# A change to a kernel

A Trainium2 kernel in Tile. Each change is traced through the code before it is run; then its result is given, and at the end why.

## The inputs

From the reference program:

~~~python
D_MODEL = 2048
BATCH = 1
SEQ = 512
DEPTH = 1
MIX_WIDTH = D_MODEL
CONV_WIDTH = MIX_WIDTH // 2
CONV_GROUP = 128
CONV_KSIZE = 3
HEAD_DIM = 128
N_HEADS = (MIX_WIDTH - CONV_WIDTH) // HEAD_DIM
N_KV = 2
GROUP_R = N_HEADS // N_KV
ATTN_WIDTH = N_HEADS * HEAD_DIM
KV_WIDTH = N_KV * HEAD_DIM
CMP_BLOCK = 32
CMP_STRIDE = 16
CMP_HIDDEN = 2 * HEAD_DIM
SEL_BLOCK = 64
SEL_TOP_N = 16
WINDOW = 512
Q_BLOCK = 128
ROPE_THETA = 10000.0
D_FF = -(-8 * D_MODEL // (3 * 256)) * 256
IN_WIDTH = 3 * CONV_WIDTH + ATTN_WIDTH + 6 * KV_WIDTH + 3 * N_HEADS
EPS = 1e-6
NEG_INF = -1e30
FORCE_BONUS = 1e4
kernel_name = 'hymba_conv_nsa_adaln_block'
_drawn_inputs = setup_inputs
def setup_inputs(seed: int = 0) -> dict:
    key = jax.random.key(seed)
    ks = jax.random.split(key, 24)
    f32 = jnp.float32
    L = DEPTH
    def nrm(k, shape, s):
        return jax.random.normal(k, shape, f32) * s
    def gain(k, shape):
        return 1.0 + 0.02 * jax.random.normal(k, shape, f32)
    return {
        'x': nrm(ks[0], (BATCH, SEQ, D_MODEL), 1.0),
        'c': nrm(ks[1], (BATCH, D_MODEL), 1.0),
        'positions': jnp.broadcast_to(jnp.arange(SEQ, dtype=jnp.int32), (BATCH, SEQ)),
        'ada_w': nrm(ks[2], (L, D_MODEL, 6 * D_MODEL), 0.5 * D_MODEL ** -0.5),
        'ada_b': nrm(ks[3], (L, 6 * D_MODEL), 0.01),
        'norm_mix': gain(ks[4], (L, D_MODEL)),
        'norm_ffn': gain(ks[5], (L, D_MODEL)),
        'w_in': nrm(ks[6], (L, D_MODEL, IN_WIDTH), D_MODEL ** -0.5),
        'conv_w': nrm(ks[7], (L, CONV_KSIZE, CONV_WIDTH), CONV_KSIZE ** -0.5),
        'cmp_pe_k': nrm(ks[8], (L, CMP_BLOCK, HEAD_DIM), 0.1),
        'cmp_k_w1': nrm(ks[9], (L, CMP_BLOCK, HEAD_DIM, CMP_HIDDEN), (CMP_BLOCK * HEAD_DIM) ** -0.5),
        'cmp_k_b1': nrm(ks[10], (L, CMP_HIDDEN), 0.01),
        'cmp_k_w2': nrm(ks[11], (L, CMP_HIDDEN, HEAD_DIM), CMP_HIDDEN ** -0.5),
        'cmp_pe_v': nrm(ks[12], (L, CMP_BLOCK, HEAD_DIM), 0.1),
        'cmp_v_w1': nrm(ks[13], (L, CMP_BLOCK, HEAD_DIM, CMP_HIDDEN), (CMP_BLOCK * HEAD_DIM) ** -0.5),
        'cmp_v_b1': nrm(ks[14], (L, CMP_HIDDEN), 0.01),
        'cmp_v_w2': nrm(ks[15], (L, CMP_HIDDEN, HEAD_DIM), CMP_HIDDEN ** -0.5),
        'q_norm': gain(ks[16], (L, HEAD_DIM)),
        'k_norm': gain(ks[17], (L, 3, HEAD_DIM)),
        'out_norm_conv': gain(ks[18], (L, CONV_WIDTH)),
        'out_norm_attn': gain(ks[19], (L, ATTN_WIDTH)),
        'w_out': nrm(ks[20], (L, MIX_WIDTH, D_MODEL), MIX_WIDTH ** -0.5),
        'ffn_w1': nrm(ks[21], (L, D_MODEL, D_FF), D_MODEL ** -0.5),
        'ffn_w3': nrm(ks[22], (L, D_MODEL, D_FF), D_MODEL ** -0.5),
        'ffn_w2': nrm(ks[23], (L, D_FF, D_MODEL), D_FF ** -0.5),
    }
def setup_inputs(seed=0):
    import zlib
    import numpy as np
    out = dict(_drawn_inputs(seed))
    spreads = {}
    factors = {'ada_b': 3.836,
     'norm_mix': 7.184,
     'norm_ffn': 8.0,
     'cmp_pe_k': 8.0,
     'cmp_k_b1': 8.0,
     'cmp_pe_v': 3.921,
     'cmp_v_b1': 64.0,
     'q_norm': 8.0,
     'k_norm': 8.0,
     'out_norm_conv': 24.874,
     'out_norm_attn': 24.633}
    for name, (base, spread) in spreads.items():
        noise = np.random.default_rng([zlib.crc32(name.encode()), seed]).standard_normal(out[name].shape)
        drawn = base * np.exp(spread * noise) if base else spread * noise
        out[name] = __import__('jax').numpy.asarray(drawn.astype(out[name].dtype))
    for name, factor in factors.items():
        out[name] = (out[name] * factor).astype(out[name].dtype)
    return out
~~~

## The kernel

This version passes the check below. Parts that the changes do not touch are left out, as marked.

~~~python
from contextlib import ExitStack
from itertools import islice
import numpy as np
import concourse.bass as bass
import concourse.tile as tile
from concourse import mybir
from concourse._compat import with_exitstack
F32 = mybir.dt.float32
F32R = mybir.dt.float32r
I32 = mybir.dt.int32
AF = mybir.ActivationFunctionType
ALU = mybir.AluOpType
# ... lines 13 to 16 left out
S = 512
NT = S // P
KC = D // P
# ... lines 20 to 55 left out
def block_kernel(ctx: ExitStack, tc: tile.TileContext, a: dict, out: bass.AP):
# ... lines 57 to 65 left out
    def load_split(ring, src, ko, n, q=nc.sync):
# ... lines 67 to 71 left out
        hi = ring[1].tile([P, 1024], F32R, tag="hi", name="whi")
        lo = ring[2].tile([P, 1024], F32R, tag="lo", name="wlo")
# ... lines 74 to 79 left out
        for s, src in zip(halves, srcs):
# ... lines 81 to 83 left out
        hi = ring[1].tile([P, 1024], F32R, tag="hi", name="whi")
        lo = ring[2].tile([P, 1024], F32R, tag="lo", name="wlo")
# ... lines 86 to 89 left out
    def mm3(ps, lhs, rhs, first, last):
        nc.tensor.matmul(ps, lhs[0], rhs[1], start=first, stop=False)
        nc.tensor.matmul(ps, lhs[1], rhs[0], start=False, stop=False)
        return nc.tensor.matmul(ps, lhs[0], rhs[0], start=False, stop=last).ins
# ... lines 94 to 105 left out
        hi = act1.tile([P, S], F32R, tag="ahi", name="ahi")
        lo = act2.tile([P, S], F32R, tag="alo", name="alo")
# ... lines 108 to 118 left out
    act1_, act2_ = ExitStack(), ExitStack()
    act1 = pool("act1", KC, stack=act1_)
    act2 = pool("act2", KC, stack=act2_)
    mst = ExitStack()
    mp = pool("masks", 1, stack=mst)
    st0 = ExitStack()
# ... lines 125 to 134 left out
    for i in range(NT):
        xt = aring.tile([P, D], F32, tag="araw", name="xt")
        nc.sync.dma_start(xt, x[i * P:(i + 1) * P, :])
        xts.append(xt)
# ... lines 139 to 154 left out
    def ada(ring, width, c0, n, got, bias=False):
# ... lines 156 to 160 left out
        for k0 in range(0, KC, step):
# ... lines 162 to 164 left out
            for k in range(k0, k0 + step):
# ... lines 166 to 168 left out
                else:
                    nc.vector.scalar_tensor_tensor(acc, w, s, acc, op0=ALU.mult, op1=ALU.add)
            yield
        got.append(acc)
    def ada_cols(psum_tile, acc, which, m, k0, n):
        ps = psum_tile()
        for c in range(n):
            cs = slice(c * P, (c + 1) * P)
# ... lines 177 to 181 left out
        if m:
            g0 = at[("norm_mix", "norm_ffn")[which]] + k0
            nc.vector.scalar_tensor_tensor(d, d, 1.0, cols[:, g0:g0 + n], op0=ALU.add, op1=ALU.mult)
# ... lines 185 to 192 left out
    def ada_bcast(row, small, dst, acc):
        nc.scalar.copy(small, quarters(acc))
# ... lines 195 to 197 left out
    main = lambda: pp.tile([P, S], F32, tag="main", name="main")
    aux = lambda: pp.tile([P, S], F32, tag="aux", name="aux")
    kvp = ExitStack()
# ... lines 201 to 212 left out
    def x_turned():
        pss = [(main if c < 4 else aux)() for c in range(7)]
# ... lines 215 to 221 left out
        nc.scalar.copy(rstd, ps)
        for c in range(7):
            t = act2.tile([P, S], F32, tag="alo", name="xnT")
            nc.scalar.copy(t, pss[c])
            xnT.append(t)
        yield
        for k in range(7, KC):
# ... lines 229 to 233 left out
            xnT.append(t)
# ... lines 235 to 237 left out
    def early_loads(k):
        cs = slice(k * P, (k + 1) * P)
        for t, raw in enumerate(pre):
            for m in range(2):
                nc.sync.dma_start(raw[:, :, m, cs], ada_v[:, t * AK:(t + 1) * AK, m * D + k * P:m * D + (k + 1) * P])
    def start_steps(k0, cn):
# ... lines 244 to 256 left out
        def ones_sum(todo, last):
            with tc.issue_after(passed[-1]) if k0 in (1, 2, 4) else ExitStack():
                for r, (lhs, w) in enumerate(todo):
                    for j in range(nq):
                        nc.tensor.matmul(ps[32 * j:32 * j + 32, :P], lhs,
                                         w[:, j, :] if len(w.shape) == 3 else w[:, j * P:(j + 1) * P],
                                         start=begin and r == 0, stop=last and r == len(todo) - 1,
                                         skip_group_check=True)
        begin = True
        for k in range(0, KC, AK):
            raw = raws[k // AK] if k0 < 2 else load(k)
            if k < own:
                with tc.issue_after(lows[-1] if k0 else normed):
                    for kk in range(AK):
                        w, s = raw[:, kk, :, :] if k0 < 2 else raw[:, kk, :nq * P], cT[:, k + kk:k + kk + 1]
                        to = acc.rearrange("p (m n) -> p m n", m=2) if k0 < 2 else acc
                        if k + kk == 0:
                            nc.vector.tensor_scalar(to, w, s, None, op0=ALU.mult)
                        else:
                            nc.vector.scalar_tensor_tensor(to, w, s, to, op0=ALU.mult, op1=ALU.add)
# ... lines 277 to 288 left out
        nc.scalar.copy(asb[:m], ps[:m, :P])
        summed.append(nc.tensor.matmul(ps[:, 256:256 + nq], asb[:m], ident[:m, 0:m:32], start=True, stop=True,
                                       skip_group_check=True).ins)
        yield
        for k in range(k0, k0 + cn):
            g0, c = at["norm_mix"] + k, 256 + cn + k - k0
            nc.vector.scalar_tensor_tensor(gsc[:, 0, k:k + 1], ps[:, c:c + 1], bcol[:, KC + k:KC + k + 1],
                                           cols[:, g0:g0 + 1], op0=ALU.add, op1=ALU.mult)
# ... lines 297 to 299 left out
    at, r0 = {}, 0
    for name, n in ROWS.items():
        src = a[name].rearrange("l (k p) -> (l k) p", p=P) if name != "conv_w" else \
            a[name][0].rearrange("t (k p) -> (t k) p", p=P)
        nc.scalar.dma_start(vrow[r0:r0 + n, :], src)
        at[name] = r0
# ... lines 306 to 312 left out
    own_raw.append(load_two(ring, [w_in[P:2 * P, c0:c0 + 512] for c0 in (CKC, CKS)]))
    junk = raw_kv.rearrange("p m g s -> p (m g s)")
    h1, h2 = slice(0, D // 2), slice(D // 2, D)
# ... lines 316 to 324 left out
    for i in range(NT):
# ... lines 326 to 329 left out
        normed = nc.vector.tensor_scalar(diag[i], ident, ss, None, op0=ALU.mult).ins
# ... lines 331 to 333 left out
    with tc.issue_after(normed):
        for dst, src, n in ((cols, vrow, nrow), (bcol, brow, NB6)):
# ... lines 336 to 339 left out
    ps_kv = [main() for _ in range(4)]
# ... lines 341 to 351 left out
    def start_columns(k0, n):
        for k in range(k0, k0 + n):
            h = raw_kv[:, k // 2 % 2, k % 2, :]
            hi, lo = parts()
            if k < 4:
                rounded.append(nc.scalar.activation(hi, xnT[k], AF.Identity, scale=gsc[:, 0, k:k + 1],
                                                    bias=shf[:, 0, k:k + 1]).ins)
                nc.vector.tensor_scalar(h, xnT[k], gsc[:, 0, k:k + 1], shf[:, 0, k:k + 1], op0=ALU.mult, op1=ALU.add)
            else:
                nc.scalar.activation(h, xnT[k], AF.Identity, scale=gsc[:, 0, k:k + 1], bias=shf[:, 0, k:k + 1])
                nc.scalar.copy(hi, h)
            lows.append(nc.vector.tensor_sub(lo, h, hi.bitcast(F32)).ins)
            hT.append((hi, lo))
        if k0 == 0:
            with tc.issue_after(summed[0]), tc.issue_after(lows[-1]), tc.issue_after(rounded[0]):
                for _ in turned:
                    pass
            with tc.issue_after(lows[-1]), tc.issue_after(rounded[0]):
# ... lines 370 to 383 left out
        for kk in range(n) if k0 < 3 else ():
            for t, (f, p) in enumerate(((0, 0), (1, 0), (0, 1))):
# ... lines 386 to 398 left out
        for c0, dst, ends in ((CKS, ksv, (0, 1, 2, 4, 8, 12, 16)), (CQ, q0, (0, 1, 2, 4, 6, 10, 14, 16))):
# ... lines 400 to 409 left out
            for i in range(NT):
                ps = aux()
                tok = slice(i * P, (i + 1) * P)
                for k in ks:
                    passed.append(mm3(ps, [h[:, tok] for h in hT[k]],
                                      [t[:, (k - ks[0]) % 2, :] for t in ws[(k - ks[0]) // 2]],
                                      k == ks[0], k == ks[-1]))
                if k0 == 0:
                    nc.scalar.copy(dst[:, i, :], ps)
                else:
                    nc.vector.tensor_add(dst[:, i, :], ps, dst[:, i, :])
                if k0 == 0 and c0 == CKS and i == 0:
                    first.append(split_two(ring, own_raw[1]))
                yield
    for i, step in enumerate(PLAN):
        weave(start_columns(*step), start_steps(*PLAN[i + 1]) if i + 1 < len(PLAN) else iter(()), (0.334, 0.43, 0.28, 0.7)[min(i, 3)])
    for m in range(2):
        for g in range(NKV):
            (nc.vector.tensor_copy if g else nc.scalar.copy)(raw_kv[:, m, g, :], ps_kv[m * NKV + g])
    gl = new_acc()
    nc.scalar.copy(gl, ps_gl)
# ... lines 431 to 440 left out
    def ffn_part(ring_, width, j):
# ... lines 442 to 446 left out
        else:
            cs = slice((j - 8) * 512, (j - 7) * 512)
            yield from ada(ring_, width, 5 * D + cs.start, 512, got, bias=True)
            nc.scalar.copy(got[0][:, :P], quarters(got[0]))
# ... lines 451 to 455 left out
    def beside(work, side, n):
        due = 0.0
        for t, _ in enumerate(work):
# ... lines 459 to 463 left out
    qk = ExitStack()
# ... lines 465 to 474 left out
    rp_ = ExitStack()
    rp = pool("rope", 1, stack=rp_, side="right")
    rt = pool("ropet", 1, stack=rp_, side="right")
    ag_ = ExitStack()
# ... lines 479 to 496 left out
    nc.vector.tensor_scalar(kk_[:, 0], ang[:, 0], 1.0 / (2 * np.pi), 0.25, op0=ALU.mult, op1=ALU.add)
    nc.vector.tensor_scalar(kk_[:, 1], ang[:, 0], 1.0 / (2 * np.pi), None, op0=ALU.mult)
    nc.vector.tensor_scalar(kk_, kk_, ROUND, ROUND, op0=ALU.add, op1=ALU.subtract)
    nc.vector.tensor_copy(ang[:, 1], ang[:, 0])
    for part in (PI2_A, PI2_B, PI2_C):
        nc.vector.scalar_tensor_tensor(ang, kk_, -part, ang, op0=ALU.mult, op1=ALU.add)
    nc.vector.tensor_scalar(ang[:, 0], ang[:, 0], np.pi / 2, None, op0=ALU.add)
# ... lines 504 to 509 left out
    for name, m, t0, t1, n in (("q", 0, 0, NT, P), ("c", 1, NT, NT + 1, NP_), ("s", 2, 0, NT, P), ("w", 3, 0, NT, P)):
        f = SCALE if name == "q" else 1.0
        for h in range(2):
            d, e = slice(h * 64, h * 64 + 64), slice(64 - h * 64, 128 - h * 64)
# ... lines 514 to 520 left out
    wst = ExitStack()
    wring = pool("aring", 2, stack=wst)
    def normed_rope(src, nh, name, i, n=P):
# ... lines 524 to 533 left out
        nc.vector.tensor_mul(u, src, bc(C[name], slice(0, HD)))
        for h in range(2):
            d, e = slice(h * 64, h * 64 + 64), slice(64 - h * 64, 128 - h * 64)
# ... lines 537 to 542 left out
    def turn_q(g, i, u):
# ... lines 544 to 546 left out
        nc.scalar.copy(qT[g][:, :, i * P:(i + 1) * P], pt.rearrange("p (h t) -> p h t", h=R))
    def take_kv(b, i, src):
        turn_kv(b, i, norm_kv(b, i, src))
    def norm_kv(b, i, src):
        nc.scalar.copy(vv[b][:, i, :], src[:, NKV * HD:])
# ... lines 552 to 558 left out
    def token_block(w, c0, lhs, order, pst):
        for j in range(0, KC, 2):
            ws = load_split(ring, rows(w, order[j], 2, c0, 512), 2, 512)
            for i in range(NT):
                for kk in range(2):
                    passed.append(mm3(pst[i], lhs(order[j] + kk, i), [t[:, kk, :] for t in ws], j + kk == 0,
# ... lines 565 to 568 left out
    HS, HK = S // 2, KC // 2
    every = list(range(KC))
    cst = ExitStack()
    cpool = pool("cmp", 1, stack=cst, side="right")
    def compress():
# ... lines 574 to 590 left out
        at_m = (slice(0, NP_), slice(64, 64 + NP_))
# ... lines 592 to 602 left out
        for l in range(0, CMP_BLOCK, 4):
            if l % 8 == 0:
                bl = [blocks(m, l) for m in range(2)]
            if l == 24:
                late = [cpool.tile([P, 8, NKV, NC_], F32, tag=f"blocks{m}", name="late", bufs=2)
                        .rearrange("p l g n -> p (l g n)") for m in range(2)]
                for m, b1n in enumerate(("cmp_k_b1", "cmp_v_b1")):
                    nc.gpsimd.dma_start(late[0][at_m[m], :256], a[b1n].to_broadcast([NP_, 256]))
                cw2 = [[late[1][:, 0:P], late[1][:, P:2 * P]], [late[1][:, 2 * P:3 * P], late[0][:, 2 * P:3 * P]]]
                for m, w2n in enumerate(("cmp_k_w2", "cmp_v_w2")):
# ... lines 613 to 623 left out
            if l + 16 < CMP_BLOCK:
                vs.append(load_v(l + 16))
# ... lines 626 to 632 left out
        with tc.issue_after(passed[-1]):
# ... lines 634 to 654 left out
        with tc.issue_after(passed[-1]):
# ... lines 656 to 663 left out
        with tc.issue_after(passed[-1]):
# ... lines 665 to 684 left out
    def conv_tile(c, k):
        raw = ring[0].tile([P, 1024], F32, tag="raw", name="raw")
        hi = ring[1].tile([P, 1024], F32R, tag="hi", name="whi")
        lo = ring[2].tile([P, 1024], F32R, tag="lo", name="wlo")
        m = 2 * 3 * P
        src = w_in[k * P:(k + 2) * P, 0:3 * 1024].rearrange("(k p) (b n) -> p k b n", p=P, b=3)
# ... lines 691 to 693 left out
        nc.scalar.copy(hi[:, :m], raw[:, :m])
        return hi, lo, nc.vector.tensor_sub(lo[:, :m], raw[:, :m], hi[:, :m].bitcast(F32)).ins
    def token_blocks():
        for c0, take in ((CKW, lambda i, ps: take_kv(1, i, ps)), (CQ + 512, lambda i, ps: take_q(1, i, ps))):
            pst = [main() for _ in range(NT)]
            yield from token_block(w_in, c0, h_tok, every, pst)
            if c0 == CQ + 512:
                first_tile.append(conv_tile(0, 0))
                held = (lambda low=first_tile[0][2]: tc.issue_after(low))
            else:
                held = ExitStack
            for i, ps in enumerate(pst):
                with held() if i > 0 else ExitStack():
# ... lines 707 to 724 left out
    at_ = ExitStack()
    op = pool("oatt", 1, stack=at_)
    khi, klo = kp2 = [[op.tile([P, 2, S], F32R, name=f"k{f}{g}") for g in range(NKV)] for f in ("hi", "lo")]
    for g in range(NKV):
        for b in range(2):
            nc.scalar.copy(khi[g][:, b, :], kT[b][g])
# ... lines 731 to 736 left out
    def attention_steps():
        units = [(g, i) for g in range(NKV) for i in range(NT)]
        plan = [[] for _ in range(R * len(units) + R + 5)]
        for u, (g, i) in enumerate(units):
            o = {}
            t = R * u + 2
            plan[t - 2].append(lambda g=g, i=i, o=o: cmp_products(g, i, o))
            plan[t - 1].append(lambda g=g, i=i, o=o: cmp_scores(g, i, o))
            plan[t].append(lambda g=g, i=i, o=o: cmp_turn(g, i, o))
            plan[t + 1].append(lambda g=g, i=i, o=o: cmp_out(g, i, o))
            for h in range(R):
                s = {}
                if h % 2 == 0:
                    plan[t + h - 1].append(lambda g=g, i=i, h=h, o=o: query_parts(g, i, o, h))
                plan[t + h].append(lambda g=g, i=i, h=h, s=s, o=o: scores(g, i, h, s, o))
                plan[t + h + 1].append(lambda g=g, i=i, h=h, s=s: turn(g, i, h, s))
                plan[t + h + 2].append(lambda g=g, i=i, h=h, s=s, o=o: values(g, i, h, s, o))
            plan[t + R + 2].append(lambda g=g, i=i, o=o: head_norm(g, i, o))
            plan[t + R + 3].append(lambda g=g, i=i, o=o: head_turn(g, i, o))
# ... lines 756 to 763 left out
    def cmp_products(g, i, o):
# ... lines 765 to 769 left out
        nc.scalar.copy(o["scT"], pc[:, :P])
# ... lines 771 to 785 left out
    def cmp_turn(g, i, o):
        pt = aux()
        nc.tensor.transpose(pt[:, :P], o["sc"].rearrange("p h n -> p (h n)"), ident)
        nc.scalar.copy(o["scT"], pt[:, :P])
    def cmp_out(g, i, o):
# ... lines 791 to 793 left out
        nc.scalar.copy(o["o4"], po.rearrange("p (h d) -> p h d", h=R))
# ... lines 795 to 803 left out
    def query_parts(g, i, o, h):
        hi, lo = o["q", h // 2] = [ap_.tile([P, 2, P], F32R, tag=t, name=t) for t in ("qhi", "qlo")]
        src = qT[g][:, h:h + 2, i * P:(i + 1) * P]
        nc.scalar.copy(hi, src)
# ... lines 808 to 830 left out
    def turn(g, i, h, s):
        wide, one = both(aux, i)
        for b in range(2):
            for kb in range(i + 1):
                ks = slice(kb * P, (kb + 1) * P)
                nc.tensor.transpose(one[b][:, ks], s["p"][b][:, ks], ident)
        tw, s["pT"] = both(ptile, i)
        for w, t in zip(wide, tw):
            nc.scalar.copy(t, w)
    def values(g, i, h, s, o):
# ... lines 841 to 845 left out
        for b in range(2):
            nc.vector.scalar_tensor_tensor(o["o4"][:, h, :], po[:, b * HD:(b + 1) * HD], s["sm"][:, b:b + 1],
                                           o["o4"][:, h, :], op0=ALU.mult, op1=ALU.add)
# ... lines 849 to 856 left out
    def head_turn(g, i, o):
# ... lines 858 to 860 left out
        gain = cols[:, at["out_norm_attn"] + g * R:at["out_norm_attn"] + (g + 1) * R, None].to_broadcast([P, R, P])
        nc.vector.tensor_mul(qT[g][:, :, i * P:(i + 1) * P], pt.rearrange("p (h t) -> p h t", h=R), gain)
    YF = {}
    form = {}
    low_of = [None]
    def y_conv(j, n, h):
        return yct[:, j:j + n, h * HS:(h + 1) * HS]
    def y_att(j, n, h):
        return qT[j // R][:, j % R:j % R + n, h * HS:(h + 1) * HS]
    def y_places(f):
        YF[f] = [act1.tile([P, S], F32, tag="ahi", name=f).rearrange("p (k n) -> p k n", k=2) for _ in range(4)]
    def y_sum(f, *jjs):
        for jj in jjs:
            to = YF[f][jj]
            c0, c1, a0, a1 = [y(2 * jj, 2, h) for y in (y_conv, y_att) for h in range(2)]
            if f == "E5":
                nc.vector.tensor_sub(to, a1, c1)
            elif f == "H7":
                nc.vector.tensor_sub(to, c0, c1)
            else:
                was, y = ("E5", c0) if f == "H6" else ("H6", a0)
                nc.vector.scalar_tensor_tensor(to, YF[was][jj], -1.0, y, op0=ALU.mult, op1=ALU.subtract)
    def y_form(p, j):
        src = {2: lambda: y_att(j, 1, 0)[:, 0], 1: lambda: y_conv(j, 1, 0)[:, 0]}.get(
            p, lambda: YF[{5: "E5", 6: "H6", 3: "H3", 7: "H7", 4: "E5"}[p]][j // 2][:, j % 2])()
        t = form[p, j] = act2.tile([P, S], F32R, tag="alo", name="form")
        nc.scalar.copy(t[:, 0:HS], src)
        nc.vector.tensor_sub(t[:, HS:S], src, t[:, 0:HS].bitcast(F32))
    beside_last = {2: [(y_form, 2, 0), (y_form, 2, 1)], 4: [(y_form, 2, 2), (y_form, 2, 3), (y_places, "H7"), (y_sum, "H7", 0, 1, 2)],
                   6: [(y_form, 2, 4), (y_form, 2, 5)], 8: [(y_form, 2, 6), (y_form, 2, 7), (y_places, "E5"), (y_sum, "E5", 0, 1)],
                   10: [(y_form, 1, 0), (y_form, 1, 1)], 12: [(y_form, 1, 2), (y_form, 1, 3), (y_places, "H6"), (y_sum, "H6", 0, 1)],
                   14: [(y_form, 1, 4), (y_form, 1, 5)]}
    ybank = {}
    WB = {}
    def conv(c):
        pst = {b: main() for b in (1, 2, 0)}
        m = 2 * 3 * P
        for k in range(0, KC, 2):
# ... lines 899 to 904 left out
            if k == 10:
                with tc.issue_after(low):
                    scale_y()
            for b in (1, 2, 0):
                for kk in range(2):
                    s = slice((kk * 3 + b) * P, (kk * 3 + b + 1) * P)
                    mm3(pst[b], [hi[:, s], lo[:, s]], hT[k + kk], k + kk == 0, k + kk == KC - 1)
                yield
        cw = lambda t: cols[:, at["conv_w"] + t * 8 + c:at["conv_w"] + t * 8 + c + 1]
        u = u_
        cc = ap_.tile([P, S], F32, tag="cc", name="cc", bufs=1)
        nc.scalar.copy(cc, pst[1])
# ... lines 917 to 920 left out
        nc.vector.scalar_tensor_tensor(y, u[:, 1:S + 1], cw(1), y, op0=ALU.mult, op1=ALU.add)
        nc.vector.scalar_tensor_tensor(y, u[:, 0:S], cw(0), y, op0=ALU.mult, op1=ALU.add)
# ... lines 923 to 925 left out
        normed_later.append((c, y, sq))
    normed_later, scaled_later = [], []
    def norm_y():
        for c, y, sq in normed_later:
# ... lines 930 to 934 left out
            gain = cols[:, at["out_norm_conv"] + c:at["out_norm_conv"] + c + 1]
            scaled_later.append((y, gain, rs))
# ... lines 937 to 966 left out
            nc.scalar.activation(half[:, :P], quarters(half), AF.Copy, scale=1.0 if j > 1 else -1.0)
            row_of(gad[j], half)
        got = []
        yield from ada(places, 1024, 2 * D + 1024, 1024, got, bias=True)
        for t in range(2):
            gate_out(2 + t, got[0][:, t * 512:(t + 1) * 512])
        yield
        yield
        for j in range(2):
            got = []
            yield from ada(places, 512, 2 * D + j * 512, 512, got, bias=True)
            gate_out(j, got[0])
            yield
        yield from ffn_part(places, 512, 2)
    later = gates_beside()
    weave(beside(convs(), later, (0.3,) * 24 + (0.56,) * 120 + (1.08,)), attention_steps(), 0.59 / 3)
    for _ in later:
        pass
    def y_units():
        yield from ((p, j) for p in (2, 1, 5) for j in range(HK))
        for j in range(0, HK, 2):
            yield from ((6, j), (6, j + 1), (3, j), (3, j + 1)) if j in (0, HK - 2) else ((6, j), (3, j), (6, j + 1), (3, j + 1))
        yield from ((p, j) for p in (7, 4) for j in range(HK))
    yu = list(y_units())
    yat = {u: n for n, u in enumerate(yu)}
    def w_block(r, c, j):
        k = (r - 1) * HK + j
        return w_out[k * P:(k + 1) * P, (2 - c) * 1024:(3 - c) * 1024].rearrange("p (a b) -> p a b", a=4)
    def in_four(t):
# ... lines 996 to 1001 stand in the diff
            nc.sync.dma_start(WB[p, j], w_block(2, 1, j))
        elif p == 1:
            for q in (1, 5, 6, 4):
                WB[q, j] = in_four(WT[j])
            nc.sync.dma_start(WB[p, j], w_block(1, 1, j))
        elif p == 5 and j < 4:
# ... lines 1008 to 1023 stand in the diff
            ts = [act1.tile([P, S], F32R, tag="ahi", name="w77") for _ in range(4)]
            hi, lo = ts[0:2], ts[2:4]
# ... lines 1026 to 1039 stand in the diff
        f = form[p, j]
        fh, fl = (f[:, h + t * P:h + (t + 1) * P] for h in (0, HS))
        hi, lo = y_hl[p, j]
        for m, (l, w) in enumerate(((fh, lo[n]), (fl, hi[n]), (fh, hi[n]))):
            nc.tensor.matmul(ps, l, w, start=m == 0 and j == 0 and p in (1, 5, 2),
                             stop=m == 2 and j == HK - 1 and p in (3, 2, 4), skip_group_check=True)
    TN = [(t, n) for t in range(2) for n in range(2)]
    def y_multiply(p, j, done=None):
        if j == 0 and p in (2, 1, 5):
            ybank[{2: "z", 1: "x", 5: "y"}[p]] = [(aux if p == 1 else main)() for _ in range(4)]
        if p == 2 and j < 2:
            if j:
                for jj in range(2):
                    for t, n in TN[:3]:
                        y_mm(p, jj, t, n)
                for jj in range(2):
                    y_mm(p, jj, 1, 1)
            return
        group = {7: 2, 4: 3}.get(p, 1)
        js = [j] if j < HK - group else range(HK - group, HK) if j == HK - 1 else ()
        for t, n in TN if js else ():
            for jj in js:
                y_mm(p, jj, t, n)
            if done and j == HK - 1:
                done(t, n)
    norm_y()
    for n in range(-5, 6):
        if n + 5 < HK:
            y_load(*yu[n + 5])
        if n + 2 >= 0:
            y_split(*yu[n + 2])
        if n >= 0:
            y_multiply(*yu[n])
    y_places("H3")
    y_sum("H3", 0, 1)
    for f in ("E5", "H6", "H3"):
        y_sum(f, 2)
    y_form(1, 6)
    with tc.issue_after(low_of[-1]):
        scale_y()
    y_form(1, 7)
    for f in ("H7", "E5", "H6", "H3"):
# ... lines 1082 to 1089 left out
    hst = ExitStack()
    hp = pool("x2T", 1, stack=hst, side="right")
    x2T = hp.tile([P, KC, S], F32, name="x2T")
    gst = ExitStack()
# ... lines 1094 to 1100 left out
    ust = ExitStack()
    twos = {}
    def x2_of(r, c, t, n):
        if (r, c) == (1, 1):
            return x2T[:, 4 * t + 2 * n:4 * t + 2 * n + 2, HS:S]
        if (r, c) == (1, 2):
            return x2T[:, HK + 4 * t + 2 * n:HK + 4 * t + 2 * n + 2, HS:S]
        if (r, c) == (2, 2):
            return YF["H3"][2 * t + n]
# ... lines 1110 to 1113 left out
    def x_load(r, c):
        for t in range(2):
            if r == 2:
                twos["x", t] = t2p.tile([P, 1024], F32, tag="t2", name="x21")
                to = in_four(twos["x", t])
            else:
                k0 = (c - 1) * HK + 4 * t
                to = x2T[:, k0:k0 + 4, HS:S]
            nc.sync.dma_start(to, x_of(r, c, t).rearrange("p (a b) -> p a b", a=4))
    def x22_load(t, n):
        nc.sync.dma_start(x2_of(2, 2, t, n), x_of(2, 2, t)[:, n * 512:(n + 1) * 512].rearrange("p (a b) -> p a b", a=2))
    def x_store(r, c, t):
        i = 2 * (r - 1) + t
        for n in range(2):
            to = xd[n][:, t, :] if (r, c) == (2, 2) else \
                out[0, i * P:(i + 1) * P, (2 - c) * 1024 + n * 512:(2 - c) * 1024 + (n + 1) * 512]
            nc.gpsimd.dma_start(to.rearrange("p (a b) -> p a b", a=2), x2_of(r, c, t, n))
# ... lines 1131 to 1146 left out
    def copies(bank):
        for t in range(2):
            twos[bank, t] = t2p.tile([P, 1024], F32, tag="t2", name=f"c{bank}")
            for n in range(2):
                nc.scalar.copy(twos[bank, t][:, n * 512:(n + 1) * 512], ybank[bank][2 * t + n])
# ... lines 1152 to 1168 left out
    def turned_x2(r, c, k0, make, scaled=True):
        ps = make()
        for k in (k0, k0 + 1):
            q = k % HK
            for t in range(2):
                src = x2_of(r, c, t, q // 4)[:, q % 4 // 2, q % 2 * P:(q % 2 + 1) * P]
                o = (k - k0) * HS + t * P
# ... lines 1176 to 1180 left out
        for k in (k0, k0 + 1):
            nc.scalar.activation(x2T[:, k, (r - 1) * HS:r * HS], ps[:, (k - k0) * HS:(k - k0 + 1) * HS], AF.Identity,
                                 scale=gsc[:, 1, k:k + 1], **({"bias": shf[:, 1, k:k + 1]} if scaled else {}))
    hC = {}
    def hc(p, k):
        return hC[p][k] if p < 3 else hC[p][:, k, :]
    def first_parts(p, k0, n):
        for k in range(k0, k0 + n):
            one = act1.tile([P, S], F32R, tag="ahi", name=f"hC{p}")
            hC.setdefault(p, []).append(one)
            src = x2T[:, (p - 1) * HK + k, 0:HS]
            nc.scalar.copy(one[:, 0:HS], src)
            nc.vector.tensor_sub(one[:, HS:S], src, one[:, 0:HS].bitcast(F32))
    def sixth():
        us = {tn: two() for tn in TN}
        for t, n in TN:
            nc.vector.tensor_mul(us[t, n], pair_of(ybank["x"][2 * t + n]), gate_of(2, n))
        for t, n in TN:
            x2 = x2_of(1, 2, t, n)
            nc.vector.tensor_add(x2, x2, us[t, n])
    steps_at = {}
    def at_unit(p, j, *todo):
        steps_at.setdefault(yat[p, j], []).extend(todo)
    def w_sum(to, j, one):
        nc.vector.tensor_add(WB[to, j], WB[to, j], WB[one, j])
    for j in range(HK):
        at_unit(*yu[6 + j // 4 if j < 7 else 9], (y_load, 1, j))
        at_unit(*yu[6 + j if j < 4 else 7 + j], (y_load, 5, j))
        if j < 4:
# ... lines 1210 to 1224 stand in the diff
    for j in range(HK):
        for p, n in ((5, 8 + j), (6, 16 + j), (3, max(23, 22 + j)), (7, 30 + j), (4, 38 + j)):
            behind_unit(*yu[n], (y_form, p, j))
    behind_unit(2, 7, (copies, "z"))
    for q, (t, n) in enumerate(TN):
        behind_unit(5, (0, 1, 3, 4)[q], (first_block, t, n))
        behind_unit(*yu[(30, 32, 33, 35)[q]], (fifth, t, n))
# ... lines 1232 to 1238 stand in the diff
    for jj in range(4):
# ... lines 1240 to 1250 stand in the diff
        if n + 2 < len(yu):
            y_split(*yu[n + 2])
        p, j = yu[n]
        y_multiply(p, j, (lambda t, m, p=p: gated(2, 2 if p == 7 else 1, t, m, "x")) if p in (7, 4) else None)
        for what, *args in behind.get(n, ()):
            what(*args)
    for t in range(2):
        x_store(2, 1, t)
    def modulated(k0, n):
        t = x2T[:, k0:k0 + n, HS:S]
        nc.vector.tensor_mul(t, t, rbs[:, None, 0:HS].to_broadcast([P, n, HS]))
        for k in range(k0, k0 + n):
            one, src, sh = hC[3][:, k, :], x2T[:, k, HS:S], shf[:, 1, k:k + 1]
            nc.scalar.activation(one[:, 0:HS], src, AF.Identity, bias=sh)
            last = nc.vector.scalar_tensor_tensor(one[:, HS:S], src, sh, one[:, 0:HS].bitcast(F32), op0=ALU.add,
                                                  op1=ALU.subtract).ins
        return last
    def shifted():
        for k in range(HK):
            to = x2T[:, k, HS:S]
            if k % 2:
                nc.vector.tensor_scalar(to, to, shf[:, 1, k:k + 1], None, op0=ALU.add)
            else:
                nc.scalar.activation(to, to, AF.Identity, bias=shf[:, 1, k:k + 1])
    def h_parts(p, src, k0, n):
        hi, lo = hC[p][:, k0:k0 + n, 0:HS], hC[p][:, k0:k0 + n, HS:S]
        nc.scalar.copy(hi, src)
        nc.vector.tensor_sub(lo, src, hi.bitcast(F32))
    rbs = dp.tile([P, S], F32, tag="d1", name="rbs")
    def second_half():
# ... lines 1281 to 1284 left out
        nc.scalar.copy(rbs[:, 0:HS], rb[:, 0:HS])
# ... lines 1286 to 1293 left out
        for k0 in range(HK, KC, 2):
            turned_x2(2, 1, k0, aux)
# ... lines 1296 to 1299 left out
    zst = ExitStack()
    zoned = {u for u in range(PLAIN + 2, NU) if u < 7 or u % 3 != 1}
    def blocks(u):
        b = {}
        pl = zone[1] if u in zoned else ring[0]
        for name in (11, "t", 22, 12, 21):
# ... lines 1306 to 1308 left out
            if name == "t":
                nc.gpsimd.dma_start(b["t"].rearrange("p (k n) -> p k n", k=HK), block(u, 12), accum_op=ALU.add)
# ... lines 1311 to 1314 left out
    def w_hi(t):
        hi = ring[1].tile([P, HK * P], F32R, tag="hi", name="whi")
        hi_ins[-1] = nc.scalar.copy(hi, t).ins
        return hi
    lo_ins = [None]
    def w_lo(t, hi):
        lo = ring[2].tile([P, HK * P], F32R, tag="lo", name="wlo")
        lo_ins[-1] = nc.vector.tensor_sub(lo, t, hi.bitcast(F32)).ins
# ... lines 1323 to 1327 left out
    def low_part(ps, wt, p, last):
        for k in range(HK):
            nc.tensor.matmul(ps[:, HS:], wt[1][:, k * P:(k + 1) * P], hc(p, k)[:, 0:HS], start=False,
# ... lines 1331 to 1334 left out
    def more(to, ps):
        for h in range(2):
            nc.vector.tensor_add(to, ps[:, h * HS:(h + 1) * HS], to)
    def take(to, ps):
        nc.scalar.copy(to, ps[:, 0:HS])
        nc.vector.tensor_add(to, ps[:, HS:], to)
    A = {(i, j): x2T[:, j * HK:(j + 1) * HK, i * HS:(i + 1) * HS] for i in range(2) for j in range(2)}
    def h_sums(step):
        if step == 0:
            with tc.issue_after(low["last"]):
                first_parts(2, 0, HK)
        elif step == 2:
            with tc.issue_after(low["last"]):
# ... lines 1348 to 1357 left out
        elif step == 9:
            with tc.issue_after(lo_ins[-1]):
                nc.vector.scalar_tensor_tensor(A[0, 1], A[0, 0], -1.0, A[0, 1], op0=ALU.mult, op1=ALU.subtract)
        elif step == 10:
            with tc.issue_after(lo_ins[-1]):
# ... lines 1363 to 1367 left out
    def plain_steps():
        os = [{"b": {}} for _ in range(PLAIN)]
        h = [slice(0, HS), slice(HS, S)]
        three = []
        def make(u, q, w, j):
# ... lines 1373 to 1378 left out
            def one(s, i):
                if j == 0:
                    o[w, i] = (main, aux)[w]()
                product(o[w, i], (s["hi"], s["lo"]), 1 + 2 * i + j, j == 0, j == 1)
            def mm(s):
                one(s, 0)
                if j == 0 and len(three) < 3:
                    three.append((one, s))
# ... lines 1387 to 1405 left out
    def strassen_steps(u):
        o = {}
        h1, h2 = slice(0, HS), slice(HS, S)
        def add(to, x, y):
            nc.vector.tensor_add(to, x, y)
        def sum6():
            add(o["b"]["t"], o["b"]["t"], o["b"][22])
        def sum7():
            add(o["b"][12], o["b"][12], o["b"][22])
        def sum4():
            add(o["b"][21], o["b"][21], o["b"]["t"])
# ... lines 1417 to 1437 left out
        def make(p, q, total, bank, first, last):
            def mm_high(s):
                if first:
                    o[bank] = (main if bank == "x" else aux)()
# ... lines 1442 to 1470 left out
    for u in range(PLAIN, NU):
# ... lines 1472 to 1475 left out
        if late:
            order.append(late)
# ... lines 1478 to 1483 left out
    def gate_sums():
        raw, acc = accs[:, 0, :], accs[:, 1, :]
        for c0 in range(0, D, 512):
            nc.gpsimd.memset(acc, 0.0)
            nc.sync.dma_start(acc[0:1, :], a["ada_b"][:, 5 * D + c0:5 * D + c0 + 512])
            for k in range(KC):
                nc.gpsimd.dma_start(raw, ada_v[:, k, 5 * D + c0:5 * D + c0 + 512])
                yield
                with tc.issue_after(lo_ins[-1]):
                    nc.vector.scalar_tensor_tensor(acc, raw, cT[:, k:k + 1], acc, op0=ALU.mult, op1=ALU.add)
            nc.scalar.copy(acc[:, :P], quarters(acc))
# ... lines 1495 to 1498 left out
    def begin(u):
        if PLAIN <= u < NU and u not in begun:
            begun.add(u)
# ... lines 1502 to 1505 left out
    def prepare(n, what):
# ... lines 1507 to 1509 left out
        if what == "sum":
            begin(s["u"])
            with tc.issue_after(lo_ins[-1]) if lo_ins[-1] else ExitStack():
# ... lines 1513 to 1524 left out
    for n, s in enumerate(order):
# ... lines 1526 to 1558 left out
        if n == 2:
# ... lines 1560 to 1562 left out
            with tc.issue_after(hi_ins[-1]):
# ... lines 1564 to 1576 left out
    def a_parts(b, p):
        with tc.issue_after(W["last"]) if W.get("last") else ExitStack():
            a_parts_(b, p)
    def a_parts_(b, p):
        n = GS[b]
        a11, a21 = (kraw[b, 0][:, :n, h * HS:(h + 1) * HS] for h in range(2))
        if p == 1:
            src = a11
        else:
            a12, a22 = (kraw[b, 1][:, :n, h * HS:(h + 1) * HS] for h in range(2))
            if p == 5:
                A_["e"] = ep.tile([P, GM, HS], F32, tag="e", name="e")
# ... lines 1589 to 1598 left out
        hi = gpp.tile([P, GM, HS], F32R, tag="ghi", name="ghi")
        lo = gpp.tile([P, GM, HS], F32R, tag="glo", name="glo")
        A_["first"] = nc.scalar.copy(hi[:, :n], src).ins
        A_["last"] = nc.vector.tensor_sub(lo[:, :n], src, hi[:, :n].bitcast(F32)).ins
        A_[b, p] = hi, lo
    def w_load(b, p, j):
# ... lines 1605 to 1612 left out
        def get(t, one):
            with tc.issue_after(W["t0"]) if p != 1 and b == 0 else ExitStack():
                ins = nc.sync.dma_start(t, one).ins
            if p == 1 and b == 0:
                W["t0"] = ins
# ... lines 1618 to 1620 left out
        elif p == 5:
            nc.gpsimd.dma_start(W[b, "t", j], block(0, 1), accum_op=ALU.add)
        elif p == 6:
            W[b, 22, j] = get(place(), block(1, 1))
        elif p == 7:
            t = W[b, "t3", j] = get(place(), block(0, 1))
            nc.gpsimd.dma_start(t, block(1, 1), accum_op=ALU.add)
        elif p == 2:
            W[b, 21, j] = get(place(), block(1, 0))
        elif p == 4:
            nc.gpsimd.dma_start(W[b, "t", j], block(1, 0), accum_op=ALU.add)
# ... lines 1632 to 1635 left out
    def w_split(b, p, j):
        t = W[b, {1: "t", 5: "t", 6: "t", 3: 22, 7: "t3", 2: 21, 4: "t"}[p], j]
        hi = w_hi(t)
        W["hi"] = hi_ins[-1]
        lo = ring[2].tile([P, HN], F32R, tag="lo", name="wlo")
        W["last"] = nc.vector.tensor_sub(lo, t, hi.bitcast(F32)).ins
        W[b, p, j] = hi, lo
    def banks(b, p):
        pools = (main, aux) if b % 2 == 0 else (aux, main)
        return {5: "y", 3: "y", 2: "z"}.get(p, "x"), pools[p in (5, 3, 2)]
    def multiply(b, p, js, done=None):
# ... lines 1647 to 1651 left out
        if (b, p, js) == (0, 1, [0]):
            hi, lo = W[b, p, 0]
            for m, (x_, w) in enumerate(((ahi, lo), (ahi, hi), (alo, hi))):
# ... lines 1655 to 1659 left out
        for t in range(2):
            tok = slice(t * P, (t + 1) * P)
            for c in range(2):
                cs = slice(c * 512, (c + 1) * 512)
                for j in js:
                    hi, lo = W[b, p, j]
                    for m, (x_, w) in enumerate(((ahi, lo), (alo, hi), (ahi, hi))):
# ... lines 1667 to 1671 left out
    def evict(b, p):
# ... lines 1673 to 1676 left out
        for t in range(2):
            for h in range(2):
                cs = slice(c * HN + h * 512, c * HN + (h + 1) * 512)
                y = y2[2 * r + t][:, cs]
                ps = bank[banks(b, p)[0]][2 * t + h]
                if b == 0 and p in (2, 5, 6, 4):
                    nc.scalar.copy(y, ps)
                else:
                    nc.vector.tensor_add(y, ps, y)
            if last and p in (3, 7, 2):
                due.append((2 * r + t, c))
# ... lines 1688 to 1693 left out
    def give_out(i, c):
        for h in range(2):
            cs = slice(c * HN + h * 512, c * HN + (h + 1) * 512)
            y = y2[i][:, cs]
            nc.vector.scalar_tensor_tensor(y, y, -1.0 if c else 1.0, gf[:, cs], op0=ALU.mult, op1=ALU.mult)
        nc.gpsimd.dma_start(out[0, i * P:(i + 1) * P, c * HN:(c + 1) * HN], y2[i][:, c * HN:(c + 1) * HN],
                            accum_op=ALU.add)
    def last_block():
        for t in range(2):
            for h in range(2):
                cs = slice(h * 512, (h + 1) * 512)
                y = y2[2 + t][:, cs]
                r = dp.tile([P, 512], F32, tag=f"d{1 + h}", name="r")
                with tc.issue_after(W["gf"]):
# ... lines 1708 to 1710 left out
    def last_tile(t, c):
        cs = slice(c * 512, (c + 1) * 512)
# ... lines 1713 to 1735 left out
    with tc.issue_after(A_["last"]), tc.issue_after(A_["first"]), tc.issue_after(W["last"]), tc.issue_after(W["hi"]):
# ... lines 1737 to 1739 left out
    for n, (b, p, j) in enumerate(units):
# ... lines 1741 to 1749 left out
        if j == 2:
# ... lines 1751 to 1754 left out
            elif last and p == 6:
                gf = krp.tile([P, GM, S], F32, tag="k0", name="k0").rearrange("p j s -> p (j s)")[:, :D]
                W["gf"] = nc.sync.dma_start(gf, gfd.to_broadcast([P, D])).ins
# ... lines 1758 to 1762 left out
        if due:
            with tc.issue_after(W["last"]):
# ... lines 1765 to 1794 left out
~~~

## The check

Each version is built for the chip and then run in the instruction-level simulator with its race detector on. The run must end, and the outputs must be finite and agree with the reference within bounds. A version can fail by a data race, a semaphore race, a deadlock, NaN or inf, wrong values, a read of memory that it has not written, or a refusal by the build. The simulator fills memory that was never written with NaN and refuses most reads of bytes that still belong to an earlier tile. Tile gives a tile its slot at its first write; tiles of one tag take their slots in the order in which the code first writes them, while other ready work may be reordered; a deadlock over slots is found when the kernel is built.

## Change 1, to the kernel above

~~~diff
--- before.py
+++ after.py
@@ -996,6 +996,10 @@
         return t.rearrange("p (a b) -> p a b", a=4)
     def ring_place():
         return in_four(ring[0].tile([P, 1024], F32, tag="raw", name="raw"))
+    added_last = []
+    def added(to, src):
+        with tc.issue_after(added_last[-1]) if added_last else ExitStack():
+            added_last.append(nc.gpsimd.dma_start(to, src, accum_op=ALU.add).ins)
     def y_load(p, j):
         if p == 2:
             WB[p, j] = ring_place()
@@ -1008,16 +1012,25 @@
             WB["b", j] = ring_place()
             nc.sync.dma_start(WB["b", j], w_block(1, 2, j))
         elif p == 5:
-            nc.gpsimd.dma_start(WB[p, j], w_block(1, 2, j), accum_op=ALU.add)
+            added(WB[p, j], w_block(1, 2, j))
         elif p == 3:
             WB[p, j] = x2T[:, 4 * j - 8:4 * j - 4, 0:HS] if j in (4, 5) else ring_place()
             nc.sync.dma_start(WB[p, j], w_block(2, 2, j))
         elif p == 7:
-            WB[p, j] = x2T[:, 4 * j:4 * j + 4, 0:HS] if j in (2, 3) else ring_place()
-            nc.sync.dma_start(WB[p, j], w_block(1, 2, j))
-            nc.gpsimd.dma_start(WB[p, j], w_block(2, 2, j), accum_op=ALU.add)
+            if j < 2:
+                to = WB[p, j] = YF["H6"][2 * j:2 * j + 2]
+            else:
+                WB[p, j] = x2T[:, 4 * j - 8:4 * j - 4, 0:HS] if j in (4, 5) else ring_place()
+                to = [WB[p, j]]
+            for c in (1, 2):
+                for n, t in enumerate(to):
+                    src = w_block(c, 2, j)[:, 4 // len(to) * n:4 // len(to) * (n + 1)]
+                    if c == 1:
+                        nc.sync.dma_start(t, src)
+                    else:
+                        added(t, src)
         elif p == 4:
-            nc.gpsimd.dma_start(WB[p, j], w_block(2, 1, j), accum_op=ALU.add)
+            added(WB[p, j], w_block(2, 1, j))
     y_hl = {}
     def y_split(p, j):
         if (p, j) == (7, 7):
@@ -1026,14 +1039,17 @@
         else:
             hi, lo = [[wtp[2 * j - 10 + h].tile([P, 1024], F32R, tag="wt", name="w4")] for h in range(2)] if p == 4 and j > 4 else \
                 ([ring[1].tile([P, 1024], F32R, tag="hi", name="whi")], [ring[2].tile([P, 1024], F32R, tag="lo", name="wlo")])
-        src = WB[p, j]
-        w = 4 // len(hi)
-        at = [slice(w * q, w * q + w) for q in range(len(hi))]
-        for h, r in zip(hi, at):
-            nc.scalar.copy(h.rearrange("p (a b) -> p a b", a=w), src[:, r])
-        for h, l, r in zip(hi, lo, at):
-            low_of[-1] = nc.vector.tensor_sub(l.rearrange("p (a b) -> p a b", a=w), src[:, r],
-                                              h.bitcast(F32).rearrange("p (a b) -> p a b", a=w)).ins
+        src, m = WB[p, j], len(hi)
+        if isinstance(src, list):
+            cuts = [(t[0][:, n * 512:(n + 1) * 512] for t in (hi, lo)) for n in range(2)]
+            todo = [(h, l, s_) for (h, l), s_ in zip(cuts, src)]
+        else:
+            todo = [(h, l, src[:, 4 // m * n:4 // m * (n + 1)]) for n, (h, l) in enumerate(zip(hi, lo))]
+        todo = [(h.rearrange("p (a b) -> p a b", b=HS), l.rearrange("p (a b) -> p a b", b=HS), s_) for h, l, s_ in todo]
+        for h, l, s_ in todo:
+            nc.scalar.copy(h, s_)
+        for h, l, s_ in todo:
+            low_of[-1] = nc.vector.tensor_sub(l, s_, h.bitcast(F32)).ins
         y_hl[p, j] = [[t[n] if len(t) == 2 else t[0][:, n * 512:(n + 1) * 512] for n in range(2)] for t in (hi, lo)]
     def y_mm(p, j, t, n):
         ps = ybank[{5: "y", 3: "y", 2: "z"}.get(p, "x")][2 * t + n]
@@ -1210,15 +1226,15 @@
             at_unit(*yu[12 + j], (w_sum, 5, j, "b"))
         at_unit(*yu[(13, 14, 15, 16, 17, 19, 25, 26)[j]], (y_load, 3, j))
         at_unit(*yu[yat[6, j] - 4], (lambda j: nc.vector.tensor_add(WB[6, j], WB[6, j], WB[3, j]), j))
-        at_unit(*yu[(28, 30, 32, 34, 37, 38, 39, 40)[j]], (y_load, 7, j))
-        at_unit(*yu[(40, 41, 41, 42, 43, 44, 44, 45)[j]], (y_load, 4, j))
+        at_unit(*yu[(24, 25, 28, 30, 32, 34, 37, 38)[j]], (y_load, 7, j))
+        at_unit(*yu[(27, 31, 35, 39, 40, 41, 42, 43)[j]], (y_load, 4, j))
     for q in (2, 3, 0, 1):
         at_unit(2, 7, (lambda q: nc.gpsimd.dma_start(ga[:, q * 512:(q + 1) * 512], gad[q].to_broadcast([P, 512])), q))
     at_unit(1, 2, (x_load, 1, 1))
     at_unit(1, 4, (x_load, 1, 2))
     for q in range(4):
         at_unit(*yu[24 + 2 * q], (x22_load, q // 2, q % 2))
-    at_unit(7, 0, (x_load, 2, 1))
+    at_unit(7, 3, (x_load, 2, 1))
     behind = {}
     def behind_unit(p, j, *todo):
         behind.setdefault(yat[p, j], []).extend(todo)
@@ -1232,7 +1248,7 @@
         behind_unit(7, q, (gated, 1, 2, t, n, "y"))
     for t in range(2):
         behind_unit(6, 0, (x_store, 1, 1, t))
-        behind_unit(7, 7, (x_store, 1, 2, t))
+        behind_unit(4, 2, (x_store, 1, 2, t))
         behind_unit(4, 1, (x_store, 2, 2, t))
     behind_unit(5, 7, (copies, "y"))
     behind_unit(6, 7, (sixth,))
@@ -1240,11 +1256,11 @@
         behind_unit(5, 2 * jj, (lambda jj: nc.vector.scalar_tensor_tensor(YF["E5"][jj], YF["H6"][jj], -1.0, YF["H7"][jj],
                                                                      op0=ALU.mult, op1=ALU.subtract), jj))
     behind_unit(7, 4, (norm_of, 0, dg0[:, 0]), (norm_of, 1, dg0[:, 1]))
-    for q, u in enumerate(((7, 5), (7, 6), (7, 7), (7, 7), (4, 0), (4, 1), (4, 2), (4, 3))):
+    for q, u in enumerate(((7, 7), (7, 7), (4, 0), (4, 0), (4, 1), (4, 1), (4, 2), (4, 2))):
         behind_unit(*u, (turned_x2, 1, 2 - q // 4, 2 * q, main))
-        behind_unit(4, (4, 4, 5, 6)[q % 4], *([(turned_x2, 2, 2, 2 * q, main, False)] if q < 4 else []))
+        behind_unit(4, (3, 4, 5, 6)[q % 4], *([(turned_x2, 2, 2, 2 * q, main, False)] if q < 4 else []))
         if q % 2 == 0:
-            behind_unit(4, q // 2, (first_parts, 1, q, 2))
+            behind_unit(4, 1 + q // 2, (first_parts, 1, q, 2))
     for n in range(6, len(yu)):
         for what, *args in [t for m in range(6 if n == 6 else 0) for t in behind.pop(m, ())] + steps_at.get(n, []):
             what(*args)
~~~

### Trace

1. The diff in order.
- `added` chains SWDGE accumulates behind the last one through `tc.issue_after`.
- `y_load(5, j)` and `y_load(4, j)` use it.
- `y_load(7, j)`: j 0 and 1 go into pairs of `YF["H6"]` tiles (act1, tag `ahi`), j 4 and 5 into `x2T[:, 4*j-8:4*j-4, 0:HS]`, and the rest into ring `raw` tiles.
- `y_split` is rewritten: a list `src` is handled through `cuts`, anything else by slices.
- Loads 7 and 4 move earlier, and `x_load(2, 1)` moves to unit (7, 3).
- `x_store(1, 2)` moves to (4, 2), and `turned_x2` and `first_parts` shift.

2. Unit numbers from `y_units`, with HK = 8. Product 2 is units 0..7, product 1 is 8..15 and product 5 is 16..23. Products 6 and 3 follow: (6,0)24 (6,1)25 (3,0)26 (3,1)27 (6,2)28 (3,2)29 (6,3)30 (3,3)31 (6,4)32 (3,4)33 (6,5)34 (3,5)35 (6,6)36 (6,7)37 (3,6)38 (3,7)39. Product 7 is 40..47 and product 4 is 48..55. Inside a turn n of the last loop, the steps come first, then the split of n+2, the multiply, and the work behind.

3. Is H6 still needed when `y_load(7, 0)` overwrites it at turn 24? `y_form(6, j)` runs behind 16+j, the last at 23. The E5 update `YF["E5"][jj], YF["H6"][jj]` runs behind (5, 2*jj), the last behind unit 22. `y_sum("H3", ...)` precedes the loop. Every reader is traced before turn 24, so the tracked write-after-read orders the DMA. This closes on the `(6, 16 + j)` entry.

4. Shapes of the new load. An H6 tile is `p (k n) -> p k n` with k=2, so [P,2,256]. `src` is `w_block(c, 2, j)[:, 2n:2n+2]`, also [P,2,256]. With c as the first argument, the blocks are (1,2) and then (2,2), as in the removed lines. For a one-entry list the slice is 0:4. The plain copy is HWDGE and the accumulate is issued from gpsimd, which is where the Trainium skill puts accumulation (its DMA page). The accumulate depends on the plain write through the tile, so Tile puts a semaphore wait there.

5. x2T places. (7,4) takes chunks 8..11 and (7,5) takes 12..15, the same places as `WB[3,4]` and `WB[3,5]`. (7,4) loads at turn 32, while (3,4), unit 33, is split in turn 31. (7,5) loads at turn 34, while (3,5), unit 35, is split in turn 33. The sums `WB[6,j] += WB[3,j]` for j=4 and 5 run at turns 28 and 30. No overwrite comes early. `turned_x2` writes those chunks from turn 48 on, after the splits of (7,4) and (7,5) at 42 and 43.

6. Product 4 loads. `WB[4, j]` is the same tile as `WB[6, j]` (`for q in (1, 5, 6, 4)`). The splits of (6,j) come at turns 22, 23, 26, 28, 30, 32, 34 and 35, and the loads at 27, 31, 35, 39, 40, 41, 42 and 43. Each load is later than its split. The chain in `added` runs in that same trace order, so it adds no backward edge among these loads.

7. Now `y_split(7, 0)`, traced in turn 38. `hi` and `lo` are the one-entry lists `[ring[1].tile(...)]` and `[ring[2].tile(...)]`, each [P,1024]. `src` is a list of two, so this line runs: `cuts = [(t[0][:, n * 512:(n + 1) * 512] for t in (hi, lo)) for n in range(2)]`. The inner parentheses are a generator expression. Its iterable `(hi, lo)` is evaluated at creation, but the element `t[0][:, n * 512:...]` is evaluated only when the generator is drawn from. Which n does it see?

8. The outer brackets are a list comprehension. It runs through n=0 and n=1 and creates two generators without drawing from either. Both close over the one variable n, which stands at 1 when the list is done. They are drawn from in the next line, `todo = [(h, l, s_) for (h, l), s_ in zip(cuts, src)]`, where `(h, l)` unpacks each. Generator 0 yields `hi[0][:, 512:1024]` and `lo[0][:, 512:1024]`, and generator 1 yields the same two views.

9. The writes that follow: `nc.scalar.copy(h, s_)` goes twice into hi columns 512..1023, first from H6[0] and then from H6[1]. The two `tensor_sub` calls likewise write lo columns 512..1023 twice. No line writes columns 0..511 of either new tile, and the rearrange with `b=HS` does not alter the range. Shapes are [P,2,256] everywhere, so no shape check objects.

10. The reader: `y_hl[7, 0]` is built with `t[0][:, n * 512:(n + 1) * 512] for n in range(2)` inside list brackets, so it is evaluated eagerly and entry 0 is columns 0..511. `y_mm(7, 0, t, 0)` in turn 40 passes `lo[0]` and `hi[0]` as the moving operand. Those bytes of the ring slot were last written by the slot's earlier tile, for the `hi` and `lo` rings have rotated through many splits. The new tile owns the slot from its first write, to columns 512..1023, and never wrote the lower half. The read meets either another tile's bytes or unwritten ones. `y_split(7, 1)` repeats this.

11. Non-list sources. For (7,7) `hi` is two [P,512] tiles, m=2, and the slices 0:2 and 2:4 match [P,2,256]. For m=1 the slice is 0:4 against [P,4,256]. The comprehension with `enumerate(zip(hi, lo))` builds its slices eagerly, so it is right. Only the list branch is damaged.

12. Slots of tag `ahi`. H6 now lives to `y_split(7, 1)` in turn 39. The four `w77` tiles come in turn 45, and the first `hC1` tiles behind unit 49. By then H7 (last form behind unit 37), E5 (last form behind 45) and H6 are all free: twelve slots for twelve tiles, so no slot cycle shows. Ring `raw` serves four product-7 tiles instead of six; its depth is left out.

13. The tail. `turned_x2(1, 2, ...)` reads `x2T[:, 8:16, HS:S]` at units 47 and 48, after `sixth` and the product 7 gating. `turned_x2(1, 1, ...)` reads chunks 0..7 of HS:S at 49 and 50, and `turned_x2(2, 2, 0)` overwrites chunks 0 and 1 at 51. `first_parts(1, 0, 2)` comes behind 49, after its chunks are written behind 47. `x_store(1, 2)` behind 50 reads chunks 8..15 of HS:S, which that turn does not overwrite. All keep their order.

14. Weighing. The load moves and tail shifts hold where the printed lines show them. The late-bound n in `cuts` is certain on every schedule: half of the hi and lo tiles of (7,0) and (7,1) is never written and is then read by the matmuls. The build has no reason shown to object. The simulator should refuse that read before any value is compared, so the forecast is a read of unwritten or stale bytes. A NaN or wrong value would be only the later sign of the same fault.

Verdict before the run: it reads memory that it has not written, or goes out of bounds (chance of passing: 3 in 100).

### Result

The version read memory that it had not written, or went out of bounds.

~~~text
RuntimeError: Attempt to read data for sbuf tensor wlo_7575 (id: 1049) accessed memory that's potentially conflicting with
  - wlo_7498 (line 1041, id: 1034)
~~~

## Trying a fix

Steps 7 to 10 found this fault. The message's `wlo_7575` is likely the `lo` tile of product 7, block 0 or 1, and `wlo_7498` the earlier tile of that ring slot, whose bytes stand in columns 0..511. A repair must bind each n before the next; a list does.

~~~diff
--- before.py
+++ after.py
@@ -1042,5 +1042,5 @@
         src, m = WB[p, j], len(hi)
         if isinstance(src, list):
-            cuts = [(t[0][:, n * 512:(n + 1) * 512] for t in (hi, lo)) for n in range(2)]
+            cuts = [[t[0][:, n * 512:(n + 1) * 512] for t in (hi, lo)] for n in range(2)]
             todo = [(h, l, s_) for (h, l), s_ in zip(cuts, src)]
         else:
~~~

With list brackets each pair is sliced while its own n stands, so columns 0..511 and 512..1023 of both tiles are written before `y_mm` reads them. No tile, slot or order changes. What remains is a second fault that the stopped run hid: a race in the moved tail. The trace found no such sign in the printed lines. Chance of passing: 88 in 100.

The patched version passed the check.

The patched version passed, so the check no longer finds the unwritten half of the tiles or another fault; it was not run on a chip. The patch cures the fault by writing both halves, adds no order and gives up no part of the change. The second fault named in the forecast as a risk did not show. The moved loads and the `added` chain were not tested alone, so they are not proven one by one.

## Why change 1 failed

The deciding rule is Python's: a generator's body reads an outer variable when it is drawn from, a list's when it is built. Before the change each source was one access pattern, cut by slices in lists built at once, so both halves were written. The refusal is the simulator's. By the code a chip would be harmed too: half the columns would be multiplied with an earlier tile's bytes.

The trace in hindsight. The trace's forecast was right, and steps 7 to 10 decided it; of the two outcomes that step 10 left open, the run showed the bytes of another tile.

Step 1 is too wide in "`y_load(5, j)` and `y_load(4, j)` use it": for j below 4 the branch `elif p == 5 and j < 4:` issues a plain copy, so only j 4 to 7 of product 5 go through `added`. Nothing later rests on it.

Step 5 is false in "`turned_x2` writes those chunks from turn 48 on". With k0 = `2 * q`, only q 4 to 7 reach chunks 8..15, and they stand at (4, 1) and (4, 2), so from turn 49. Its conclusion on the order stands.

The pass of the patched version bears out, for this check, what the trace concluded on the reuse of H6, the `ahi` slots and the moved tail, and it shows that the depth of ring `raw`, which step 12 left open, is enough.

To carry over. When a change builds tile slices in a generator or a lambda that uses an outer loop variable, check whether it is drawn from or called only after that variable has moved on. Then list the columns really written against those read.
